# A change to a kernel

A Trainium2 kernel in raw Bass. Each change is traced through the code before it is run; then its result is given, and at the end why.

## The inputs

From the reference program:

~~~python
D_MODEL = 1024
BATCH = 1
SEQ = 512
DEPTH = 2
N_MIXERS = 3
POOL_WINDOWS = (2, 4, 8, 16)
POOL_GROUPS = len(POOL_WINDOWS)
POOL_GROUP_DIM = D_MODEL // POOL_GROUPS
SGU_CHUNK = 128
SGU_WIDTH = D_MODEL
SGU_HEAD_DIM = 128
SGU_HEADS = SGU_WIDTH // SGU_HEAD_DIM
MLA_HEADS = 16
MLA_Q_LORA = 256
MLA_KV_LORA = 128
MLA_NOPE = 128
MLA_ROPE = 64
MLA_V = 128
ROPE_THETA = 10000.0
Q_BLOCK = 128
D_FF = 4 * D_MODEL
RMS_EPS = 1e-6
LN_EPS = 1e-5
MAX_POS_OFFSET = 4096
N_POOL_LAYERS = len(range(0, DEPTH, N_MIXERS))
N_SGU_LAYERS = len(range(1, DEPTH, N_MIXERS))
N_MLA_LAYERS = len(range(2, DEPTH, N_MIXERS))
DEPTH_2 = 1
HEAD_DIM = 64
D_ATTN = D_MODEL // 2
D_RWKV = D_MODEL - D_ATTN
N_Q_HEADS = D_ATTN // HEAD_DIM
N_KV_HEADS = max(1, N_Q_HEADS // 4)
Q_PER_KV = N_Q_HEADS // N_KV_HEADS
D_KV = N_KV_HEADS * HEAD_DIM
WINDOW = 128
BLOCK = 128
N_BUCKETS = 32
MAX_DISTANCE = 128
N_RWKV_HEADS = D_RWKV // HEAD_DIM
LORA_DECAY = 64
LORA_ICLR = 64
LORA_GATE = 128
def setup_inputs(seed=0):
    out = dict(first_inputs(seed))
    for name, value in second_inputs(seed + 1).items():
        if name != "x":
            out[name + "_2"] = value
    return out
def setup_inputs(seed=0):
    import zlib
    import numpy as np
    out = dict(_drawn_inputs(seed))
    spreads = {}
    factors = {'sgu_ln_g': 2.818,
     'sgu_ln_b': 8.0,
     'norm_mix_post_2': 3.461,
     'norm_ffn_pre_2': 3.413,
     'norm_ffn_post_2': 4.987,
     'sinks_2': 8.0,
     'ln_x_g_2': 4.145,
     'ln_x_b_2': 4.465,
     'conv_b_2': 3.446}
    for name, (base, spread) in spreads.items():
        noise = np.random.default_rng([zlib.crc32(name.encode()), seed]).standard_normal(out[name].shape)
        drawn = base * np.exp(spread * noise) if base else spread * noise
        out[name] = __import__('jax').numpy.asarray(drawn.astype(out[name].dtype))
    for name, factor in factors.items():
        out[name] = (out[name] * factor).astype(out[name].dtype)
    return out
~~~

## The kernel

This version passes the check below. Parts that the changes do not touch are left out, as marked.

~~~python
import math
from contextlib import ExitStack
import numpy as np
import concourse.bass as bass
from concourse import mybir
F32 = mybir.dt.float32
FR = mybir.dt.float32r
ACT = mybir.ActivationFunctionType
ALU = mybir.AluOpType
AX = mybir.AxisListType.X
P = 128
D = 1024
# ... lines 13 to 57 left out
    at = np.arange(P + 16)[None, :]
# ... lines 59 to 74 left out
SLABS = {"mlp0": 0, "sgu_in": 41, "sgu_out": 49, "mlp1": 53, "proj": 94, "w_out": 104, "ffn": 108}
N_SLABS = 168
GROUPS = {"mlp0": 0, "sgu_in": 10, "sgu_out": 14, "mlp1": 16, "proj": 26, "w_out": 31, "ffn": 33}
# ... lines 78 to 114 left out
    earlier = [r for r in range(s) if raw_slot(r) == raw_slot(s)]
# ... lines 116 to 123 left out
    return sum(count for (q, j), count in ADA1_UNITS.items() if stage_slab("mlp0", q, j) <= s)
# ... lines 125 to 135 left out
    count = {"act": 0, "dve": 0}
# ... lines 137 to 165 left out
WIDE_EMPTIED = [(WIDE_EMPTIER[name], sum(WIDE_EMPTIER[n] == WIDE_EMPTIER[name] for n, _ in WIDE[:x + 1]))
                for x, (name, _) in enumerate(WIDE)]
ADA_ORDER = (2, 0, 3, 1, 4, 5, 6, 8, 7, 9, 10, 11)
ADA_SLOT = (0, 1, 2, 3, 0, 2, 1, 3, 0, 2, 1, 3)
ADA1_LOADS = 24
ADA_SUMMED = (4,) * 4 + (1,) * 6 + (8,) * 2
ADA_STEPS = [m + (1 < m < 8) for m in ADA_SUMMED]
# ... lines 173 to 185 stand in the diff
MILESTONE = {name: n + 1 for names in MILESTONES.values() for n, name in enumerate(names)}
MILESTONE_OF = {name: engine for engine, names in MILESTONES.items() for name in names}
class Sems:
    def __init__(self, nc):
        self.nc, self.handles = nc, {}
    def __call__(self, name):
        if name in MILESTONE_OF:
            name = f"{MILESTONE_OF[name]}_milestone"
# ... lines 194 to 199 stand in the diff
    def on(self, ins):
        ins.then_inc(self.sem, 1)
        self.n += 1
        return self.n
class Quartered:
    def __init__(self, place, tmp, stage, between=None, raw_more=None):
# ... lines 206 to 228 left out
class Places:
    def __init__(self, nc):
        def keep(name, shape, dt=F32):
            return nc.alloc_sbuf_tensor(name, shape, dt)
        self.xT = keep("xT", [P, DT, T])
# ... lines 234 to 237 left out
        self.gain = keep("gain", [P, 48])
        self.rstd_diag = keep("rstd_diag", [P, 4, P])
        self.rstd_rows = keep("rstd_rows", [P, 4])
        self.scale_rows = keep("scale_rows", [P, 2, 4])
        self.tmp = keep("tmp", [P, 2, T])
        self.sink = keep("sink", [P, 8])
        self.c_act = keep("c_act", [P, DT])
        self.mean_ones = keep("mean_ones", [P, P])
        self.ones = keep("ones", [P, P])
        self.eps = keep("eps", [P, 3])
# ... lines 248 to 250 left out
        self.bank = nc.alloc_psum_tensor("bank", [P, 8, 512], F32)
        def stage(to, side=None):
# ... lines 253 to 263 left out
        ring = rings(0)
# ... lines 265 to 284 left out
        self.h_hi = place("h_hi", [P, DT, T], FR)
        self.h_lo = place("h_lo", [P, DT, T], FR)
# ... lines 287 to 296 left out
        self.sq_c = place("sq_c", [P, 4, T])
# ... lines 298 to 302 left out
        self.g_hi = place("g_hi", [P, DT, T], FR)
        self.g_lo = place("g_lo", [P, DT, T], FR)
# ... lines 305 to 316 left out
        self.scale = place("scale", [P, T])
# ... lines 318 to 339 left out
        self.bias = place_brief("bias", [P, 8, 256])
# ... lines 341 to 357 left out
        self.rows = place_s("rows", [P, 2, 3, 2, 2, 64])
# ... lines 359 to 377 left out
        w_hi = place("w_hi1", [P, 2, 4, 512], FR)
# ... lines 379 to 387 left out
        ring = rings(2)
# ... lines 389 to 393 left out
        self.conv = place("conv", [P, 2, T])
        s.close()
# ... lines 396 to 401 stand in the diff
        self.x_rows2 = self.xT[:, :, :].rearrange("p (n k) t -> p n (k t)", n=4)
        self.post_g, self.pre_g = (self.bT[:, 2 * q:2 * q + 2].rearrange("p i t -> p (i t)") for q in range(2))
        self.first_rstd = self.rstd_diag[:, :, :].rearrange("p j t -> p (j t)")
    def ring(self, s):
        hi, lo = self.rings[0 if s < SLABS["w_out"] else 1 if s < SLABS["ffn"] else 2]
        slot = s % 2 if s < SLABS["w_out"] else (s - SLABS["w_out"]) % 2
        return hi[slot], lo[slot]
# ... lines 409 to 422 left out
    def modv(self, layer, part, k):
        a = 54 * layer + 8 * part + k
        return self.mod[:, a:a + 1]
LAST_APART = (NORM_MIX1, NORM_MLP1)
LAST_ORDER = ((0, 0), (0, 1), (0, 2), (0, 3), (1, 2), (1, 3), (1, 0), (1, 1))
def additions(norm):
    return 6 if norm in LAST_APART else 7
def added(norm, k):
    return "dve_added", sum(additions(n) for n in ADDED_ON_DVE[:ADDED_ON_DVE.index(norm)]) + k
# ... lines 432 to 516 left out
        slot, place, before = raw_slot(s), m.raw_place(s), raw_before(s)
        if s in (4, 5):
            sy.wait_ge(sem("normed_lo"), 8)
            sy.wait_ge(sem("x_moved"), 16)
        elif slot >= 2 and s == SLABS["mlp1"] + slot:
            sy.wait_ge(sem("slab_used"), SLABS["mlp1"])
# ... lines 523 to 525 left out
            sy.wait_ge(sem("hi_made"), before + 1)
            sy.wait_ge(sem("lo_made"), before + 1)
# ... lines 528 to 547 left out
            sy.wait_ge(sem("hi_made"), stage_slab("mlp0", 3, 0))
            sy.wait_ge(sem("lo_made"), stage_slab("mlp0", 3, 0))
# ... lines 550 to 558 left out
def tensor_program(te, t, m, sem):
    bank, ident, ones = m.bank, m.ident, m.ones
    halves = [slice(0, 64), slice(64, 128)]
    def in_halves(out, stationary, moving, start, stop):
        for rr in halves:
            mm = te.matmul(out[rr], stationary[:, rr], moving, start=start, stop=stop, skip_group_check=True)
        return mm
    def emptied(group, n):
        engine, count = EMPTIED[group][n]
        te.wait_ge(sem(f"{engine}_emptied"), count)
    def slab(s, group, hi, lo, first, last, before_k=None, before_n=None, weights_stationary=True, k_outer=False, after_n=None, before_tile=None, after_k=None, b=0):
        w_hi, w_lo = m.ring(s)
        te.wait_ge(sem("hi_made"), s + 1)
        te.wait_ge(sem("lo_made"), s + 1)
        order = [(n, k) for k in range(4) for n in range(4)] if k_outer else [(n, k) for n in range(4) for k in range(4)]
        for n, k in order:
# ... lines 575 to 581 left out
            if weights_stationary:
                three = ((w_hi[:, k, tile], hi[:, k]), (w_hi[:, k, tile], lo[:, k]),
                         (w_lo[:, k, tile], hi[:, k]))
            else:
                three = ((hi[:, k, tile], w_hi[:, k]), (hi[:, k, tile], w_lo[:, k]),
# ... lines 587 to 593 stand in the diff
                after_n(n)
            if after_k and n == 3 and k < 3:
                after_k(k)
        mm.then_inc(sem("slab_used"), 1)
    def product(stage, q, name, block, b, before, start=True):
        s = product_slab(stage, q, name)
        st, slot = m.quartered[stage], BLOCK_SLOT[block.partition("_")[0]]
        w_hi, w_lo = m.ring(s)
        te.wait_ge(sem("hi_made"), s + 1)
        te.wait_ge(sem("lo_made"), s + 1)
        te.wait_ge(sem("block_hi"), block_count(stage, q, block))
        te.wait_ge(sem("block_lo"), block_count(stage, q, block))
        for n in range(2):
            before(n)
            tile = slice(P * n, P * n + P)
            for k in range(4):
                hi, lo = st.hi[:, slot, k, tile], st.lo[:, slot, k, tile]
                for j, (x, w) in enumerate(((hi, w_hi), (hi, w_lo), (lo, w_hi))):
                    mm = te.matmul(bank[:, b + n], x, w[:, k], start=start and k == 0 and j == 0, stop=k == 3 and j == 2,
                                   skip_group_check=True)
            if n == 0 and (stage, q, name) == ("ffn", 3, "a22"):
                mm.then_inc(sem("tile_full"), 1)
        mm.then_inc(sem("slab_used"), 1)
    def products(stage, q, last_group):
        def updated(q, name):
            def before(n):
# ... lines 620 to 633 left out
    def keep_busy(s, times, b=6):
        w_hi = m.ring(s)[0]
        te.wait_ge(sem("hi_made"), s + 1)
        for _ in range(times):
            te.matmul(bank[:, b], w_hi[:, 0, 0:P], w_hi[:, 0], start=True, stop=True)
    def norm_mean(norm, squares):
        name, count = added(norm, additions(norm))
        te.wait_ge(sem(name), count)
        apart = norm in LAST_APART
        for j in range(4):
            mm = in_halves(bank[:, 4, j:j + 1], squares[:, 3, P * j:P * j + P], m.mean_ones[:, 0:1], j == 0, not apart)
        if apart:
            te.wait_ge(sem("squared"), 8 * norm + 8)
            for j in range(4):
                mm = in_halves(bank[:, 4, j:j + 1], squares[:, 0, P * j:P * j + P], m.mean_ones[:, 0:1], False, True)
        mm.then_inc(sem("meaned"), 1)
    def norm_spread(norm):
        te.wait_ge(sem("diag_made"), norm + 1)
# ... lines 652 to 659 stand in the diff
        mm = te.transpose(bank[:, 7, P * j:P * j + P], m.vec_rows[:, j], ident)
    mm.then_inc(sem("vec_turned"), 1)
    te.wait_ge(sem("bands_in"), 16)
    te.wait_ge(sem("set_up"), MILESTONE["set_up"])
    te.matmul(bank[:, 4, 0:64].rearrange("p (g t) -> p g t", g=4), ones[:, :], m.bands[:, 0, :, 0:16],
              start=True, stop=True).then_inc(sem("band_summed"), 1)
# ... lines 666 to 678 left out
    def ada_rows(i):
        slot = ADA_SLOT[i]
        if i == 0:
            te.wait_ge(sem("silu_made"), MILESTONE["silu_made"])
# ... lines 683 to 686 left out
        for k in range(first, 8):
            strip = slice(32 * (k % 4), 32 * (k % 4) + 32)
            mm = te.matmul(bank[strip, 6 + i % 2], m.c_wide[:, k], m.ada_ring[:, slot, k], start=k < first + 4, stop=k >= 4,
                           skip_group_check=True)
# ... lines 691 to 741 left out
    te.wait_ge(sem("rel_masked"), MILESTONE["rel_masked"])
    te.wait_ge(sem("band_sums_copied"), MILESTONE["band_sums_copied"])
    te.matmul(bank[0:8, 4, 0:384], m.rel[:, :], m.buckets[:, :], start=True, stop=True).then_inc(sem("looked_up"), 1)
# ... lines 745 to 753 left out
    te.wait_ge(sem("table_made"), MILESTONE["table_made"])
# ... lines 755 to 758 left out
    mm.then_inc(sem("meaned"), 1)
# ... lines 760 to 769 left out
    def mlp(layer, norm):
# ... lines 771 to 782 left out
        for q in range(4):
            for g in range(2):
                group, s = g0 + 2 * q + g, stage_slab(stage, q, 2 * g)
                starting = layer == 0 and q + g == 0
                for k in range(2):
                    def before_n(n):
# ... lines 789 to 794 left out
                    def before_k(kk):
                        normed(norm, 4 * k + kk)
                    def after_n(n):
                        if q == plain and g == 0:
                            for o in turned.get((k, n), ()):
                                rows_back(layer, o)
# ... lines 801 to 808 stand in the diff
            if q < plain:
                products(stage, q, g0 + 2 * q + 1)
        for g in range(2):
            group, s = g0 + 8 + g, stage_slab(stage, plain, 4 + 2 * g)
            for k in range(2):
                def before_n(n):
                    emptied(group - 1, n)
                def before_k(kk):
                    te.wait_ge(sem("u_hi_made"), 8 * layer + 4 * k + kk + 1)
                    te.wait_ge(sem("u_lo_made"), 8 * layer + 4 * k + kk + 1)
                def after_n(n):
# ... lines 820 to 843 left out
    def two_slabs(name, g, hi, lo, before_k=None, weights_stationary=True, k_outer=False, beside=None):
        group, s = GROUPS[name] + g, SLABS[name] + 2 * g
        for k in range(2):
            def before_n(n):
                emptied(group - 1, n)
            def wait_k(kk):
                before_k(4 * k + kk)
            def after_n(n):
                if beside:
                    beside(k, n)
            slab(s + k, group, hi[:, 4 * k:4 * k + 4], lo[:, 4 * k:4 * k + 4], k == 0, k == 1,
                 wait_k if before_k else None, before_n, weights_stationary, k_outer and k == 0, after_n)
            after_n(3)
# ... lines 857 to 863 stand in the diff
            for q in range(2):
                mm = te.matmul(bank[:, 6 + q], ones[0:1, :], m.bs_row[0:1, 512 * q:512 * q + 512], start=True, stop=True)
            mm.then_inc(sem("bs_spread"), 1)
        elif (k, n) == (1, 1):
            te.wait_ge(sem("ws_masked"), MILESTONE["ws_masked"])
            te.wait_ge(sem("bs_copied"), MILESTONE["bs_copied"])
            for q in range(2):
                mm = te.matmul(bank[:, 6 + q], ones[:, :], m.wsT[:, 4 * q:4 * q + 4].rearrange("p h t -> p (h t)"), start=True, stop=True)
            mm.then_inc(sem("ws_summed"), 1)
# ... lines 873 to 891 left out
    two_slabs("sgu_in", 2, m.h_hi, m.h_lo)
    two_slabs("sgu_in", 3, m.h_hi, m.h_lo, beside=first_heads)
    ada1_sum(ADA1_LOADS)
# ... lines 895 to 906 stand in the diff
        te.wait_ge(sem("second_added"), 7)
        for j in range(4):
            mm = in_halves(bank[:, 4, 4 + j:5 + j], m.first_rstd[:, P * j:P * j + P], m.mean_ones[:, 0:1], True, True)
        mm.then_inc(sem("second_meaned"), 1)
    def scale_spread():
        te.wait_ge(sem("scale_diag"), MILESTONE["scale_diag"])
        te.matmul(m.rstd_bank, ones[:, :], m.first_rstd, start=True, stop=True).then_inc(sem("scale_spread"), 1)
    def first_spread():
        te.wait_ge(sem("scale_copied"), MILESTONE["scale_copied"])
# ... lines 916 to 921 left out
        te.wait_ge(sem("first_copied"), MILESTONE["first_copied"])
        for i in range(4):
            mm = te.matmul(bank[:, 4 + i], m.lora[0:64, P * i:P * i + P], m.zT[0:64, 0], start=True, stop=True)
        mm.then_inc(sem("decay_full"), 1)
    def rates():
        te.wait_ge(sem("decay_copied"), MILESTONE["decay_copied"])
        for i in range(4):
            mm = te.matmul(bank[:, 4 + i], m.lora[64:128, P * i:P * i + P], m.zT[64:128, 0], start=True, stop=True)
        mm.then_inc(sem("rates_full"), 1)
    def key_norms():
        te.wait_ge(sem("keys_squared"), MILESTONE["keys_squared"])
        te.wait_ge(sem("rates_copied"), MILESTONE["rates_copied"])
# ... lines 934 to 939 left out
        te.wait_ge(sem("key_norms_spread"), MILESTONE["key_norms_spread"])
# ... lines 941 to 959 left out
        group, s = GROUPS["proj"] + place, SLABS["proj"] + 2 * place
# ... lines 961 to 1018 left out
        tok = slice(P * j, P * j + P)
# ... lines 1020 to 1026 left out
        tok = slice(P * j, P * j + P)
# ... lines 1028 to 1072 left out
        b, at = s_at[c]
# ... lines 1074 to 1109 left out
        b, at = s_at[c]
        te.wait_ge(sem("pt_made"), u + 1)
        before = 2 * u if c else 2 * (u - 2) + 1
# ... lines 1113 to 1206 left out
        group, s = GROUPS["w_out"] + g, SLABS["w_out"] + 2 * g
# ... lines 1208 to 1231 left out
        w_hi, w_lo = m.ring(s)
        te.wait_ge(sem("hi_made"), s + 1)
        te.wait_ge(sem("lo_made"), s + 1)
# ... lines 1235 to 1248 left out
        mm.then_inc(sem("slab_used"), 1)
# ... lines 1250 to 1268 left out
def scalar_program(se, t, m, sem):
    bank = m.bank
# ... lines 1271 to 1276 left out
    def split_to(until):
        for s in range(made["slabs"], min(until + 1, N_SLABS)):
            stage, q, product = product_of(s)
            if product in ("s1", "s3"):
                se.wait_ge(sem("raw_added"), 64 * quarter(stage, q) + (32 if product == "s1" else 64))
            elif product in SUMMED_HERE:
                se.wait_ge(sem("sum_made"), 2 * quarter(stage, q) + (1 if product == "s2" else 2))
            else:
                se.wait_ge(sem(f"raw_in{raw_slot(s)}"), 32 * raw_loads(s))
            if s >= 2:
                se.wait_ge(sem("slab_used"), s - 1)
            se.activation(m.ring(s)[0], m.raw_place(s), ACT.Copy).then_inc(sem("hi_made"), 1)
            made["slabs"] = s + 1
    def emptied(group, n):
        engine, count = EMPTIED[group][n]
        se.wait_ge(sem(f"{engine}_emptied"), count)
    def full(last_slab, group, n):
        if n < 3:
            se.wait_ge(sem("tile_full"), 3 * group + n + 1)
        else:
            se.wait_ge(sem("slab_used"), last_slab + 1)
    def square(norm, k, src, squares):
        if k >= 4:
            name, count = added(norm, k - 3)
            se.wait_ge(sem(name), count)
        place = squares[:, (k - 1) % 3] if k else squares[:, 3]
        se.activation(place, src, ACT.Square).then_inc(sem("squared"), 1)
    def root(norm):
        se.wait_ge(sem("meaned"), norm + 1)
# ... lines 1306 to 1312 stand in the diff
                ins = se.activation(hi[:, k], m.tmp[:, k % 2], ACT.Copy)
            ins.then_inc(sem("normed_hi"), 1)
    se.dma_start(m.bands[:, :, :, :].rearrange("p b g t -> p (b g t)"), t["bands"]).then_inc(sem("bands_in"), 16)
    se.wait_ge(sem("vec_ready"), MILESTONE["vec_ready"])
    se.activation(m.c_act[:, :], m.vec[:, VEC_AT["c"]:VEC_AT["c"] + 8], ACT.Silu)
    se.activation(m.c_wide[:, :, 0], m.vec[:, VEC_AT["c"]:VEC_AT["c"] + 8], ACT.Silu).then_inc(sem("silu_made"), 1)
    se.wait_ge(sem("set_up"), MILESTONE["set_up"])
# ... lines 1320 to 1324 left out
    se.activation(m.x_ms[:, :], m.x_ms[:, :], ACT.Sqrt, scale=1.0 / D, bias=m.eps[:, 0:1]).then_inc(sem("x_rooted"), 1)
# ... lines 1326 to 1328 left out
    se.wait_ge(sem("band_summed"), MILESTONE["band_summed"])
    se.activation(m.band_sums[:, :, :].rearrange("p g t -> p (g t)"), bank[:, 4, 0:64], ACT.Copy).then_inc(sem("band_sums_copied"), 1)
# ... lines 1331 to 1335 left out
            se.wait_ge(sem("looked_up"), MILESTONE["looked_up"])
            se.activation(m.table[:, :], bank[0:8, 4, 0:384], ACT.Copy).then_inc(sem("table_made"), 1)
# ... lines 1338 to 1348 left out
            se.wait_ge(sem("slab_used"), product_slab(stage, q, {"t3": "s1", "t4": "a11"}[name]) + 1)
        elif q:
            se.wait_ge(sem("slab_used"), product_slab(stage, q - 1, "a22") + 1)
# ... lines 1352 to 1365 left out
    def mlp(layer, norm, next_norm, h_shift):
        stage = f"mlp{layer}"
        s0, g0, st = SLABS[stage], GROUPS[stage], m.quartered[stage]
# ... lines 1369 to 1379 stand in the diff
                s, group = stage_slab(stage, q, 2 * g), g0 + 2 * q + g
                def relu(n):
                    full(s + 1, group, n)
# ... lines 1383 to 1385 left out
                def squared(n):
# ... lines 1387 to 1391 left out
                        se.wait_ge(sem("slab_used"), product_slab(stage, q - 1, "a22") + 1)
# ... lines 1393 to 1456 left out
        se.activation(m.pooled[:, k], m.xT[:, k], ACT.Square).then_inc(sem("squared"), 1)
# ... lines 1458 to 1467 left out
        s, group = SLABS["sgu_in"] + 2 * g, GROUPS["sgu_in"] + g
        split_to(s + 1)
        if g == 1:
            se.wait_ge(sem("bs_spread"), MILESTONE["bs_spread"])
# ... lines 1472 to 1485 left out
    for g in range(2):
        s = SLABS["sgu_out"] + 2 * g
        for k in range(2):
            split_to(s + k + 1)
            if g and k == 0:
# ... lines 1491 to 1499 stand in the diff
    root(NORM_FINAL)
    se.wait_ge(sem("second_mean_scaled"), MILESTONE["second_mean_scaled"])
    se.activation(m.scale_rows[:, 1], m.scale_rows[:, 1], ACT.Sqrt, bias=m.eps[:, 0:1]).then_inc(sem("second_rooted"), 1)
    split_to(SLABS["proj"] + 2)
    se.wait_ge(sem("scale_spread"), MILESTONE["scale_spread"])
# ... lines 1505 to 1517 left out
    def keys_squared():
# ... lines 1519 to 1535 left out
    def empty(place, tiles):
        s, group = SLABS["proj"] + 2 * place, GROUPS["proj"] + place
        for n in tiles:
# ... lines 1539 to 1541 left out
            if place == 0:
                emptied(GROUPS["proj"], n)
                se.activation(dest[o], m.bT[:, n], ACT.Copy, scale=m.one_less[:, o - 6:o - 5]).then_inc(sem("shift_started"), 1)
            elif o < 6:
                se.activation(dest[o], bank[:, b], ACT.Copy, scale=0.125 if o < 4 else 1.0).then_inc(sem("act_emptied"), 1)
            else:
# ... lines 1548 to 1554 stand in the diff
    first = SLABS["proj"]
    for n in range(4):
        normed_hi((n,))
# ... lines 1558 to 1787 left out
def vector_program(ve, t, m, sem):
# ... lines 1789 to 1796 left out
    def split_to(until):
        for s in range(made["slabs"], min(until + 1, N_SLABS)):
            ve.wait_ge(sem("hi_made"), s + 1)
            hi, lo = m.ring(s)
            ve.tensor_tensor(lo, m.raw_place(s), hi.bitcast(F32), ALU.subtract).then_inc(sem("lo_made"), 1)
            made["slabs"] = s + 1
    def full(last_slab, group, n):
        if n < 3:
            ve.wait_ge(sem("tile_full"), 3 * group + n + 1)
        else:
            ve.wait_ge(sem("slab_used"), last_slab + 1)
    def emptied(group, n):
        engine, count = EMPTIED[group][n]
        ve.wait_ge(sem(f"{engine}_emptied"), count)
    def inverse_and_diagonal(norm):
        ve.wait_ge(sem("rooted"), norm + 1)
        n = own.on(ve.reciprocal(m.rstd_rows[:, :], m.rstd_rows[:, :]))
        ve.wait_ge(own.sem, n)
        ve.tensor_tensor(m.rstd_diag[:, :, :], ident.unsqueeze(1).broadcast_to([P, 4, P]),
                         m.rstd_rows[:, :].unsqueeze(2).broadcast_to([P, 4, P]), ALU.mult).then_inc(sem("diag_made"), 1)
    def add_square(norm, k, squares):
        before = 8 * norm + k + 1
        ve.wait_ge(sem("squared"), before)
        if k > 1:
            name, count = added(norm, k - 1)
# ... lines 1822 to 1828 stand in the diff
                ve.wait_ge(sem("normed_hi"), at + k - 1)
                ve.wait_ge(sem("normed_lo"), at + k - 1)
            ve.scalar_tensor_tensor(out=m.tmp[:, k % 2], in0=src[:, k], scalar=gain(k), in1=m.rstd_bank,
                                    op0=ALU.mult, op1=ALU.mult).then_inc(sem("scaled"), 1)
        scale(ks[0])
        for k in ks:
            if k + 1 in ks:
                scale(k + 1)
            ve.wait_ge(sem("scaled"), at + k + 1)
            ve.wait_ge(sem("normed_hi"), at + k + 1)
            if shift:
                ins = ve.scalar_tensor_tensor(out=lo[:, k], in0=m.tmp[:, k % 2], scalar=shift(k), in1=hi[:, k].bitcast(F32),
                                              op0=ALU.add, op1=ALU.subtract)
            else:
                ins = ve.tensor_tensor(lo[:, k], m.tmp[:, k % 2], hi[:, k].bitcast(F32), ALU.subtract)
            ins.then_inc(sem("normed_lo"), 1)
# ... lines 1845 to 2039 left out
    def mlp(layer, norm, next_norm, first_norm):
# ... lines 2041 to 2095 left out
        for g in range(2):
# ... lines 2097 to 2108 left out
            for n in range(4):
# ... lines 2110 to 2115 left out
                elif g and n:
                    add_square(next_norm, o - 1, sq)
        if layer:
            for o in range(4, 8):
# ... lines 2120 to 2128 stand in the diff
                                op0=ALU.mult, op1=ALU.subtract).then_inc(sem("gained_lo"), 1)
    def add_second_square(o):
        ve.wait_ge(sem("second_squared"), o + 1)
# ... lines 2132 to 2222 left out
    for g in range(2):
        s, group = SLABS["sgu_out"] + 2 * g, GROUPS["sgu_out"] + g
        for k in range(2):
            split_to(s + k + 1)
# ... lines 2227 to 2239 stand in the diff
    ve.wait_ge(sem("rooted"), NORM_FINAL + 1)
    n = own.on(ve.reciprocal(first_rows, m.rstd_rows[:, :]))
# ... lines 2242 to 2256 left out
    at = VEC_AT["rwkv_shift_mix_2"]
    ve.tensor_scalar(m.one_less[:, 0:14], m.vec[:, at:at + 14], -1.0, 1.0, ALU.mult, ALU.add).then_inc(sem("mix_complement"), 1)
    at = VEC_AT["k_a_2"]
# ... lines 2260 to 2262 left out
    def shift(place, tiles):
        for n in tiles:
            o, b = PROJ_TILES[place][n], 4 * (place == 4) + n
            if o >= 6:
                shifted["n"] += 1
                ve.wait_ge(sem("shift_started"), shifted["n"])
                ve.scalar_tensor_tensor(out=dest[o][:, 1:], in0=bank[:, b, 0:T - 1], scalar=m.col("rwkv_shift_mix_2", o - 6),
                                        in1=dest[o][:, 1:], op0=ALU.mult, op1=ALU.add).then_inc(sem("dve_emptied"), 1)
# ... lines 2271 to 2313 left out
    def r_decayed():
        for i in range(4):
            ve.wait_ge(sem("dve_emptied"), EMPTIED[GROUPS["proj"] + 3][i][1])
            ins = ve.tensor_tensor(m.rT[:, i], m.rT[:, i], m.cum[:, i], ALU.mult)
        ins.then_inc(sem("r_decayed"), 1)
    def inverses(high, low):
# ... lines 2320 to 2322 left out
        for r in range(high, low - 1, -1):
# ... lines 2324 to 2329 left out
            ins = ve.tensor_tensor(m.y[:, 0:r, r:32], m.y[:, 0:r, r:32], part, ALU.subtract)
# ... lines 2331 to 2335 left out
    def scaled_out(n):
        full(first + 1, GROUPS["proj"], n)
        ve.tensor_tensor(m.bT[:, n], bank[:, n], m.scale[:, :], ALU.mult).then_inc(sem("dve_emptied"), 1)
    def first_shift(n):
        o = PROJ_TILES[0][n]
        ve.wait_ge(sem("shift_started"), n + 1)
# ... lines 2342 to 2348 stand in the diff
            ve.wait_ge(sem("normed_lo"), at_scaled + k - 1)
        ve.scalar_tensor_tensor(out=m.tmp[:, k % 2], in0=m.xT[:, k], scalar=m.gain[:, 40 + k:41 + k], in1=m.scale[:, :],
                                op0=ALU.mult, op1=ALU.mult).then_inc(sem("scaled"), 1)
    def normed_lo(k):
        ve.wait_ge(sem("scaled"), at_scaled + k + 1)
# ... lines 2354 to 2713 left out
def gpsimd_program(ge, t, m, sem):
# ... lines 2715 to 2757 left out
    for q in range(QUARTERS["mlp1"]):
        add("mlp1", q, "s1", 1, 1)
        add("mlp1", q, "s3", 1, 0)
# ... lines 2761 to 2768 stand in the diff
    for part in range(2):
        gg = slice(16 * part, 16 * part + 16)
# ... lines 2771 to 2779 left out
    def unit_scaled(u):
# ... lines 2781 to 2786 left out
        for q, src in enumerate((m.kkT, m.bT)):
            ins = ge.tensor_tensor(m.kend[:, q].rearrange("p i (c s) -> p i c s", c=2),
# ... lines 2789 to 2871 left out
~~~

## The check

Each version is built for the chip and then run in the instruction-level simulator with its race detector on. The run must end, and the outputs must be finite and agree with the reference within bounds. A version can fail by a data race, a semaphore race, a deadlock, NaN or inf, wrong values, a read of memory that it has not written, or a refusal by the build. The simulator fills memory that was never written with NaN and refuses most reads of bytes that still belong to an earlier tile.

## Change 1, to the kernel above

~~~diff
--- before.py
+++ after.py
@@ -173,13 +173,13 @@
 NORM_MLP0, NORM_MIX1, NORM_MLP1, NORM_FINAL = range(4)
 ADDED_ON_DVE = (NORM_MIX1, NORM_MLP1, NORM_FINAL)
 NORM_PROJ = "proj"
-NORMED = {NORM_MLP0: 0, NORM_MIX1: 1, NORM_MLP1: 2, NORM_PROJ: 3}
+NORM_AT = {NORM_MLP0: 0, NORM_MIX1: 8, NORM_MLP1: 16, NORM_PROJ: 28}
 MILESTONES = {
-    "pe": ("vec_turned", "band_summed", "looked_up", "ws_turned", "bs_spread", "ws_summed", "second_meaned", "scale_spread", "decay_full", "rates_full",
+    "pe": ("vec_turned", "band_summed", "looked_up", "ws_turned", "bs_spread", "ws_summed", "half_full0", "half_full1", "half_full2", "half_full3", "half_meaned", "half_spread", "second_meaned", "scale_spread", "decay_full", "rates_full",
             "key_norms_full", "key_norms_turned"),
-    "act": ("silu_made", "x_rooted", "band_sums_copied", "table_made", "bs_copied", "v_rooted", "second_rooted", "scale_copied", "first_copied", "decay_copied", "rates_copied", "keys_squared",
+    "act": ("silu_made", "x_rooted", "band_sums_copied", "table_made", "bs_copied", "v_rooted", "half_squared4", "half_squared5", "half_squared6", "half_squared7", "half_rooted", "half_copied", "rest_copied", "second_rooted", "scale_copied", "first_copied", "decay_copied", "rates_copied", "keys_squared",
             "key_norms_rooted"),
-    "dve": ("rel_masked", "set_up", "vec_ready", "mix_gain0", "mix_gain1", "pool_gain0", "pool_gain1", "low_gain", "high_gain", "ws_masked", "second_mean_scaled", "scale_diag", "keys_scaled", "key_norms_spread", "kk_normed",
+    "dve": ("rel_masked", "set_up", "vec_ready", "mix_gain0", "mix_gain1", "pool_gain0", "pool_gain1", "low_gain", "high_gain", "ws_masked", "half_mixed4", "half_mixed5", "half_added4", "half_mixed6", "half_added5", "half_mixed7", "half_added6", "half_diag", "second_mean_scaled", "scale_diag", "keys_scaled", "key_norms_spread", "kk_normed",
             "a_decayed", "k_scaled", "r_decayed", "inverted", "state_cleared", "post_half", "last_half"),
     "pool": ("y_zeroed", "y_cleared", "xt_cleared", "half_set"),
 }
@@ -194,6 +194,8 @@
         if name not in self.handles:
             self.handles[name] = self.nc.alloc_semaphore(name)
         return self.handles[name]
+def reached(engine, sem, name):
+    engine.wait_ge(sem(name), MILESTONE[name])
 class Tally:
     def __init__(self, sem):
         self.sem, self.n = sem, 0
@@ -396,6 +398,7 @@
         self.last_g = self.tmp[:, :, :].rearrange("p a t -> p (a t)")
         self.ident = self.cst("ident")
         self.rstd_bank = self.bank[:, 5]
+        self.rstd_copy = self.rstd_diag[:, :, :].rearrange("p j t -> p (j t)")
         self.rT = self.ar[:, :, 1]
         self.kk = self.ar[:, :, 0]
         self.x_before = [a[:, 2 * q:2 * q + 2].rearrange("p i t -> p (i t)") for a in (self.kkT, self.vvT) for q in range(2)]
@@ -587,7 +590,7 @@
                          (lo[:, k, tile], w_hi[:, k]))
             for j, (x, y) in enumerate(three):
                 mm = te.matmul(bank[:, b + n], x, y, start=first and k == 0 and j == 0, stop=last and k == 3 and j == 2,
-                               skip_group_check=s == SLABS["ffn"] + 1)
+                               skip_group_check=s in (SLABS["mlp1"] + 1, SLABS["ffn"] + 1))
             if last and k == 3 and n < 3:
                 mm.then_inc(sem("tile_full"), 1)
             if after_n and k == 3 and n < 3:
@@ -652,8 +655,9 @@
         te.matmul(m.rstd_bank, ones[:, :], m.rstd_diag[:, :, :].rearrange("p j t -> p (j t)"),
                   start=True, stop=True).then_inc(sem("spread"), 1)
     def normed(norm, k):
-        te.wait_ge(sem("normed_hi"), 8 * NORMED[norm] + k + 1)
-        te.wait_ge(sem("normed_lo"), 8 * NORMED[norm] + k + 1)
+        at = NORM_AT[norm] + (4 if norm == NORM_MLP1 else 0)
+        te.wait_ge(sem("normed_hi"), at + k + 1)
+        te.wait_ge(sem("normed_lo"), at + k + 1)
     te.wait_ge(sem("ident_in"), 16)
     te.wait_ge(sem("vec_in"), 16)
     for j in range(4):
@@ -801,8 +805,11 @@
                     def after_k(kk):
                         if k == 0:
                             (lambda: ada_rows(8), lambda: (ada_sums(8), ada_rows(9)), lambda: ada_sums(9))[kk]()
+                    if layer and q + g + k == 0:
+                        mlp1_by_halves()
+                        continue
                     slab(s + k, group, m.h_hi[:, 4 * k:4 * k + 4], m.h_lo[:, 4 * k:4 * k + 4], k == 0, k == 1,
-                         before_k if q + g == 0 else None, before_n, k_outer=starting, after_n=after_n,
+                         before_k if q + g == 0 else None, before_n, k_outer=starting or layer == 1 and q + g == 0, after_n=after_n,
                          after_k=after_k if starting else None)
                     after_n(3)
                     slab_done(s + k)
@@ -857,7 +864,7 @@
     def spatial_weights(k, n):
         if (k, n) == (0, 3):
             te.wait_ge(sem("ws_in"), 32)
-            te.wait_ge(sem("scaled"), 8 * NORMED[NORM_MIX1] + 8)
+            te.wait_ge(sem("scaled"), NORM_AT[NORM_MIX1] + 8)
             for hh in range(DT):
                 mm = te.transpose(bank[:, 4 + hh // 4, P * (hh % 4):P * (hh % 4) + P], m.ws[:, hh], ident)
             mm.then_inc(sem("ws_turned"), 1)
@@ -895,12 +902,90 @@
     mix_head(4)
     mix_head(5)
     two_slabs("sgu_out", 0, m.g_hi, m.g_lo, gated, beside=last_heads)
-    two_slabs("sgu_out", 1, m.g_hi, m.g_lo)
-    keep_busy(SLABS["mlp1"], 8)
-    norm_mean(NORM_MLP1, m.sq_c)
-    keep_busy(SLABS["mlp1"], 6)
-    norm_spread(NORM_MLP1)
-    keep_busy(SLABS["mlp1"], 14)
+    def half_mean(h):
+        tokens = range(2 * h, 2 * h + 2)
+        to = bank[:, 4 if h else 0]
+        if h:
+            name, count = added(NORM_MLP1, additions(NORM_MLP1))
+            te.wait_ge(sem(name), count)
+        else:
+            reached(te, sem, "half_added6")
+        for j in tokens:
+            in_halves(to[:, j:j + 1], m.sq_c[:, 3, P * j:P * j + P], m.mean_ones[:, 0:1], j == 2 * h, False)
+        if h:
+            te.wait_ge(sem("squared"), 8 * NORM_MLP1 + 8)
+        else:
+            reached(te, sem, "half_squared7")
+        for j in tokens:
+            mm = in_halves(to[:, j:j + 1], m.sq_c[:, 0, P * j:P * j + P], m.mean_ones[:, 0:1], False, True)
+        mm.then_inc(sem("meaned" if h else "half_meaned"), 1)
+    def half_spread(h):
+        if h:
+            te.wait_ge(sem("diag_made"), NORM_MLP1 + 1)
+            to = bank[:, 5, 256:512]
+        else:
+            reached(te, sem, "half_diag")
+            to = bank[:, 1, 0:256]
+        te.matmul(to, ones[:, :], m.rstd_diag[:, 2 * h:2 * h + 2].rearrange("p j t -> p (j t)"),
+                  start=True, stop=True).then_inc(sem("spread" if h else "half_spread"), 1)
+    def sgu_out_by_halves():
+        group, s = GROUPS["sgu_out"] + 1, SLABS["sgu_out"] + 2
+        w_hi, w_lo = m.ring(s)
+        te.wait_ge(sem("hi_made"), s + 1)
+        te.wait_ge(sem("lo_made"), s + 1)
+        for h in range(2):
+            tok = slice(256 * h, 256 * h + 256)
+            for n in range(4):
+                tile = slice(P * n, P * n + P)
+                for k in range(4):
+                    for j, (a, b) in enumerate(((w_hi, m.g_hi), (w_hi, m.g_lo), (w_lo, m.g_hi))):
+                        mm = te.matmul(bank[:, 4 + n, tok], a[:, k, tile], b[:, k, tok], start=h == 0 and k == 0 and j == 0, stop=False,
+                                       skip_group_check=True)
+        mm.then_inc(sem("slab_used"), 1)
+        w_hi, w_lo = m.ring(s + 1)
+        te.wait_ge(sem("hi_made"), s + 2)
+        te.wait_ge(sem("lo_made"), s + 2)
+        for h in range(2):
+            tok = slice(256 * h, 256 * h + 256)
+            for n in range(4):
+                tile = slice(P * n, P * n + P)
+                if h:
+                    reached(te, sem, f"half_mixed{4 + n}")
+                for k in range(4):
+                    for j, (a, b) in enumerate(((w_hi, m.g_hi), (w_hi, m.g_lo), (w_lo, m.g_hi))):
+                        mm = te.matmul(bank[:, 4 + n, tok], a[:, k, tile], b[:, 4 + k, tok], start=False, stop=k == 3 and j == 2,
+                                       skip_group_check=True)
+                    if k == 3 and h == 0:
+                        mm.then_inc(sem(f"half_full{n}"), 1)
+                    elif k == 3 and n < 3:
+                        mm.then_inc(sem("tile_full"), 1)
+                    if (h, n, k) == (1, 0, 3):
+                        half_mean(0)
+                    elif (h, n, k) == (1, 2, 1):
+                        half_spread(0)
+        mm.then_inc(sem("slab_used"), 1)
+    def mlp1_by_halves():
+        s, at = SLABS["mlp1"], NORM_AT[NORM_MLP1]
+        w_hi, w_lo = m.ring(s)
+        te.wait_ge(sem("hi_made"), s + 1)
+        te.wait_ge(sem("lo_made"), s + 1)
+        reached(te, sem, "half_copied")
+        for h in range(2):
+            tok = slice(256 * h, 256 * h + 256)
+            for k in range(4):
+                te.wait_ge(sem("normed_hi"), at + 4 * h + k + 1)
+                te.wait_ge(sem("normed_lo"), at + 4 * h + k + 1)
+                for n in range(4):
+                    tile = slice(P * n, P * n + P)
+                    for j, (a, b) in enumerate(((w_hi, m.h_hi), (w_hi, m.h_lo), (w_lo, m.h_hi))):
+                        mm = te.matmul(bank[:, n, tok], a[:, k, tile], b[:, k, tok], start=h == 0 and k == 0 and j == 0, stop=False,
+                                       skip_group_check=True)
+                if (h, k) == (0, 0):
+                    half_mean(1)
+                elif (h, k) == (0, 1):
+                    half_spread(1)
+        mm.then_inc(sem("slab_used"), 1)
+    sgu_out_by_halves()
     mlp(1, NORM_MLP1)
     def two_means():
         norm_mean(NORM_FINAL, m.quartered["mlp1"].squares)
@@ -1306,7 +1391,7 @@
         se.activation(m.rstd_rows[:, :], bank[:, 4, 0:4], ACT.Sqrt, bias=m.eps[:, 0:1]).then_inc(sem("rooted"), 1)
     def normalise_hi(norm, hi, shift=None, ks=range(DT)):
         for k in ks:
-            se.wait_ge(sem("scaled"), 8 * NORMED[norm] + k + 1)
+            se.wait_ge(sem("scaled"), NORM_AT[norm] + k + 1)
             if shift:
                 ins = se.activation(hi[:, k], m.tmp[:, k % 2], ACT.Identity, bias=shift(k))
             else:
@@ -1369,11 +1454,13 @@
         sq, plain = st.squares, QUARTERS[stage]
         if layer == 0:
             split_to(0)
-        root(norm)
-        normalise_hi(norm, m.h_hi, h_shift, range(4))
         if layer == 0:
+            root(norm)
+            normalise_hi(norm, m.h_hi, h_shift, range(4))
             split_to(1)
-        normalise_hi(norm, m.h_hi, h_shift, range(4, 8))
+            normalise_hi(norm, m.h_hi, h_shift, range(4, 8))
+        else:
+            second_norm(norm, h_shift)
         split_to(s0 + 1)
         for q in range(4):
             for g in range(2):
@@ -1491,9 +1578,55 @@
                 for o in range(4):
                     emptied(GROUPS["sgu_out"], o)
                     square(NORM_MLP1, o, m.xT[:, o], m.sq_c)
-    for o in range(4, 8):
-        emptied(GROUPS["sgu_out"] + 1, o - 4)
-        square(NORM_MLP1, o, m.xT[:, o], m.sq_c)
+    def second_norm(norm, shift):
+        at, tokens = NORM_AT[norm], (slice(0, 256), slice(256, 512))
+        def half_square(h, k):
+            if h:
+                emptied(GROUPS["sgu_out"] + 1, k - 4)
+            else:
+                reached(se, sem, f"half_mixed{k}")
+            if h == 0 and k == 7:
+                reached(se, sem, "half_added4")
+            else:
+                name, count = added(norm, k - 3)
+                se.wait_ge(sem(name), count)
+            se.activation(m.sq_c[:, (k - 1) % 3, tokens[h]], m.xT[:, k, tokens[h]], ACT.Square).then_inc(
+                sem("squared" if h else f"half_squared{k}"), 1)
+        def half_root(h):
+            if h:
+                se.wait_ge(sem("meaned"), norm + 1)
+            else:
+                reached(se, sem, "half_meaned")
+            se.activation(m.rstd_rows[:, 2 * h:2 * h + 2], bank[:, 4 if h else 0, 2 * h:2 * h + 2], ACT.Sqrt,
+                          bias=m.eps[:, 0:1]).then_inc(sem("rooted" if h else "half_rooted"), 1)
+        def half_copy(h):
+            se.wait_ge(sem("scaled"), at + 4 * h + 1)
+            se.activation(m.rstd_copy[:, tokens[h]], bank[:, 5 if h else 1, tokens[h]], ACT.Copy).then_inc(
+                sem("rest_copied" if h else "half_copied"), 1)
+        def half_hi(h, k):
+            se.wait_ge(sem("scaled"), at + 4 * h + k + 1)
+            se.activation(m.h_hi[:, k, tokens[h]], m.tmp[:, k % 2, tokens[h]], ACT.Identity, bias=shift(k)).then_inc(sem("normed_hi"), 1)
+        for k in range(4, 8):
+            half_square(0, k)
+        half_root(0)
+        half_square(1, 4)
+        half_square(1, 5)
+        half_hi(0, 0)
+        half_copy(0)
+        half_square(1, 6)
+        half_hi(0, 1)
+        half_square(1, 7)
+        half_root(1)
+        half_hi(0, 2)
+        half_hi(0, 3)
+        half_hi(1, 0)
+        half_copy(1)
+        for k in range(1, 4):
+            half_hi(1, k)
+        split_to(SLABS["mlp1"] + 1)
+        for k in range(4, 8):
+            se.wait_ge(sem("scaled"), at + 4 + k + 1)
+            se.activation(m.h_hi[:, k], m.tmp[:, k % 2], ACT.Identity, bias=shift(k)).then_inc(sem("normed_hi"), 1)
     mlp(1, NORM_MLP1, NORM_FINAL, lambda k: m.modv(1, 3, k))
     split_to(SLABS["proj"] + 1)
     se.wait_ge(sem("second_meaned"), MILESTONE["second_meaned"])
@@ -1548,7 +1681,7 @@
                 se.activation(dest[o], bank[:, b], ACT.Copy, scale=m.one_less[:, o - 6:o - 5]).then_inc(sem("shift_started"), 1)
     def normed_hi(ks):
         for k in ks:
-            se.wait_ge(sem("scaled"), 8 * NORMED[NORM_PROJ] + k + 1)
+            se.wait_ge(sem("scaled"), NORM_AT[NORM_PROJ] + k + 1)
             if k % 4 == 0:
                 se.wait_ge(sem("slab_used"), first + k // 4 + 1)
             se.activation(m.h_hi[:, k], m.tmp[:, k % 2], ACT.Copy).then_inc(sem("normed_hi"), 1)
@@ -1822,7 +1955,7 @@
             ve.wait_ge(sem(name), count)
         ve.tensor_tensor(squares[:, 3], squares[:, 3], squares[:, (k - 1) % 3], ALU.add).then_inc(sem("dve_added"), 1)
     def normalise_lo(norm, src, lo, hi, gain, shift=None, ks=range(DT)):
-        at = 8 * NORMED[norm]
+        at = NORM_AT[norm]
         ve.wait_ge(sem("spread"), norm + 1)
         def scale(k):
             if k >= 2:
@@ -2120,9 +2253,105 @@
                 add_square(next_norm, o, sq)
                 add_second_square(o)
     def second_norm():
+        norm, at, tokens = NORM_MLP1, NORM_AT[NORM_MLP1], (slice(0, 256), slice(256, 512))
+        def half_mixed(h, o):
+            if h:
+                full(SLABS["sgu_out"] + 3, GROUPS["sgu_out"] + 1, o - 4)
+            else:
+                reached(ve, sem, f"half_full{o - 4}")
+            ve.scalar_tensor_tensor(out=m.xT[:, o, tokens[h]], in0=bank[:, o, tokens[h]], scalar=m.modv(1, 2, o), in1=m.xT[:, o, tokens[h]],
+                                    op0=ALU.mult, op1=ALU.add).then_inc(sem("dve_emptied" if h else f"half_mixed{o}"), 1)
+        def half_added(h, k):
+            if h:
+                ve.wait_ge(sem("squared"), 8 * norm + k + 1)
+                name, count = added(norm, k - 1)
+                ve.wait_ge(sem(name), count)
+            else:
+                reached(ve, sem, f"half_squared{k}")
+                name, count = added(norm, 3)
+                ve.wait_ge(sem(name), count)
+                if k > 4:
+                    reached(ve, sem, f"half_added{k - 1}")
+            ve.tensor_tensor(m.sq_c[:, 3, tokens[h]], m.sq_c[:, 3, tokens[h]], m.sq_c[:, (k - 1) % 3, tokens[h]], ALU.add).then_inc(
+                sem("dve_added" if h else f"half_added{k}"), 1)
+        def half_inverse(h):
+            if h:
+                ve.wait_ge(sem("rooted"), norm + 1)
+            else:
+                reached(ve, sem, "half_rooted")
+            rows = m.rstd_rows[:, 2 * h:2 * h + 2]
+            n = own.on(ve.reciprocal(rows, rows))
+            ve.wait_ge(own.sem, n)
+            ve.tensor_tensor(m.rstd_diag[:, 2 * h:2 * h + 2], ident.unsqueeze(1).broadcast_to([P, 2, P]),
+                             rows.unsqueeze(2).broadcast_to([P, 2, P]), ALU.mult).then_inc(sem("diag_made" if h else "half_diag"), 1)
+        def half_scale(h, k):
+            if k >= 2:
+                ve.wait_ge(sem("normed_hi"), at + 4 * h + k - 1)
+                ve.wait_ge(sem("normed_lo"), at + 4 * h + k - 1)
+            if k:
+                reached(ve, sem, "rest_copied" if h else "half_copied")
+                by = m.rstd_copy[:, tokens[h]]
+            elif h:
+                ve.wait_ge(sem("spread"), norm + 1)
+                by = bank[:, 5, tokens[h]]
+            else:
+                reached(ve, sem, "half_spread")
+                by = bank[:, 1, tokens[h]]
+            ve.scalar_tensor_tensor(out=m.tmp[:, k % 2, tokens[h]], in0=m.xT[:, k, tokens[h]], scalar=m.gain[:, 24 + k:25 + k], in1=by,
+                                    op0=ALU.mult, op1=ALU.mult).then_inc(sem("scaled"), 1)
+        def half_lo(h, k):
+            ve.wait_ge(sem("scaled"), at + 4 * h + k + 1)
+            ve.wait_ge(sem("normed_hi"), at + 4 * h + k + 1)
+            ve.scalar_tensor_tensor(out=m.h_lo[:, k, tokens[h]], in0=m.tmp[:, k % 2, tokens[h]], scalar=m.modv(1, 3, k),
+                                    in1=m.h_hi[:, k, tokens[h]].bitcast(F32), op0=ALU.add, op1=ALU.subtract).then_inc(sem("normed_lo"), 1)
+        def scale(k):
+            before = at + (8 if k < 6 else 4 + k - 1)
+            ve.wait_ge(sem("normed_hi"), before)
+            ve.wait_ge(sem("normed_lo"), before)
+            ve.scalar_tensor_tensor(out=m.tmp[:, k % 2], in0=m.xT[:, k], scalar=m.gain[:, 24 + k:25 + k], in1=m.rstd_copy,
+                                    op0=ALU.mult, op1=ALU.mult).then_inc(sem("scaled"), 1)
         ve.wait_ge(sem("gain_made"), 2)
-        inverse_and_diagonal(NORM_MLP1)
-        normalise_lo(NORM_MLP1, m.xT, m.h_lo, m.h_hi, lambda k: m.gain[:, 24 + k:25 + k], lambda k: m.modv(1, 3, k))
+        half_mixed(0, 4)
+        half_mixed(0, 5)
+        half_added(0, 4)
+        half_mixed(0, 6)
+        half_added(0, 5)
+        half_mixed(0, 7)
+        half_added(0, 6)
+        half_mixed(1, 4)
+        half_inverse(0)
+        half_mixed(1, 5)
+        half_added(1, 4)
+        half_scale(0, 0)
+        half_mixed(1, 6)
+        half_lo(0, 0)
+        half_scale(0, 1)
+        half_added(1, 5)
+        half_mixed(1, 7)
+        half_lo(0, 1)
+        half_added(1, 6)
+        half_scale(0, 2)
+        half_inverse(1)
+        half_lo(0, 2)
+        half_scale(0, 3)
+        half_lo(0, 3)
+        half_scale(1, 0)
+        half_lo(1, 0)
+        half_scale(1, 1)
+        half_scale(1, 2)
+        half_lo(1, 1)
+        half_scale(1, 3)
+        half_lo(1, 2)
+        half_lo(1, 3)
+        split_to(SLABS["mlp1"] + 1)
+        scale(4)
+        for k in range(4, 8):
+            if k < 7:
+                scale(k + 1)
+            ve.wait_ge(sem("scaled"), at + 4 + k + 1)
+            ve.wait_ge(sem("normed_hi"), at + 4 + k + 1)
+            ve.scalar_tensor_tensor(out=m.h_lo[:, k], in0=m.tmp[:, k % 2], scalar=m.modv(1, 3, k), in1=m.h_hi[:, k].bitcast(F32),
+                                    op0=ALU.add, op1=ALU.subtract).then_inc(sem("normed_lo"), 1)
     def gained_lo(o):
         ve.wait_ge(sem("gained_hi"), o + 1)
         ve.scalar_tensor_tensor(out=m.h_lo[:, o], in0=m.xT[:, o], scalar=m.gain[:, 40 + o:41 + o], in1=m.h_hi[:, o].bitcast(F32),
@@ -2227,13 +2456,10 @@
             if g and k == 0:
                 for o in range(1, 4):
                     add_square(NORM_MLP1, o, m.sq_c)
-        for n in range(4):
-            o = 4 * g + n
+        for n in range(4 if g == 0 else 0):
             full(s + 1, group, n)
-            ve.scalar_tensor_tensor(out=m.xT[:, o], in0=bank[:, n], scalar=m.modv(1, 2, o), in1=m.xT[:, o],
+            ve.scalar_tensor_tensor(out=m.xT[:, n], in0=bank[:, n], scalar=m.modv(1, 2, n), in1=m.xT[:, n],
                                     op0=ALU.mult, op1=ALU.add).then_inc(sem("dve_emptied"), 1)
-            if g and n:
-                add_square(NORM_MLP1, o - 1, m.sq_c)
     mlp(1, NORM_MLP1, NORM_FINAL, second_norm)
     split_to(SLABS["proj"] + 1)
     first_rows, rows = m.scale_rows[:, 0], m.scale_rows[:, 1]
@@ -2342,7 +2568,7 @@
         shifted["n"] += 1
         ve.scalar_tensor_tensor(out=dest[o][:, 1:], in0=m.bT[:, n, 0:T - 1], scalar=m.col("rwkv_shift_mix_2", o - 6),
                                 in1=dest[o][:, 1:], op0=ALU.mult, op1=ALU.add).then_inc(sem("first_shifted"), 1)
-    at_scaled = 8 * NORMED[NORM_PROJ]
+    at_scaled = NORM_AT[NORM_PROJ]
     def normed_scaled(k):
         if k >= 2:
             ve.wait_ge(sem("normed_hi"), at_scaled + k - 1)
@@ -2761,8 +2987,8 @@
     ge.wait_ge(sem("slab_used"), SLABS["proj"])
     ge.dma_start(m.lora[0:64, :], t["w_decay_up_2"]).then_inc(sem("lora_in"), 16)
     ge.dma_start(m.lora[64:128, :], t["w_iclr_up_2"]).then_inc(sem("lora_in"), 16)
-    ge.wait_ge(sem("normed_lo"), 8 * NORMED[NORM_PROJ] + 8)
-    ge.wait_ge(sem("normed_hi"), 8 * NORMED[NORM_PROJ] + 8)
+    ge.wait_ge(sem("normed_lo"), NORM_AT[NORM_PROJ] + 8)
+    ge.wait_ge(sem("normed_hi"), NORM_AT[NORM_PROJ] + 8)
     ge.dma_start(m.tmp[:, 1], t["w_gate_up_2"]).then_inc(sem("gate_in"), 16)
     ge.wait_ge(sem("exps_made"), 2)
     ge.tensor_copy(m.pc[:, :, :], m.cum[:, :, :].rearrange("p i (c s) -> p i c s", s=64)[:, :, :, 63]).then_inc(sem("decayed"), 1)
~~~

### Trace

1. Hunks in order.
 - `NORMED` becomes `NORM_AT` with starts 0, 8, 16, 28, and 6 PE, 7 ACT and 8 DVE milestones are added.
 - `reached` is a milestone wait.
 - `rstd_copy` is a view over all of `rstd_diag`.
 - `skip_group_check` also covers slab 54, and `normed` adds 4 for NORM_MLP1.
 - In PE `mlp`, slab 53 goes to `mlp1_by_halves` and slab 54 becomes k-outer.
 - PE group sgu_out 1 moves to banks 4-7 in token halves. Means use banks 0 and 4, spreads use banks 1 and 5, and `keep_busy` is removed.
 - ACT and DVE each get a split norm. The DVE emptying of sgu_out group 1 moves into `second_norm`.
 - The proj uses and the gpsimd waits take `NORM_AT`.

2. Do the milestone lists match issue order?
 - PE: `half_full0..3` come at h=0, `half_meaned` at (1,0,3), `half_spread` at (1,2,1). That is the list.
 - ACT: squares 4-7, root(0), copy(0), copy(1) match.
 - DVE: mixed4, mixed5, added4, mixed6, added5, mixed7, added6, then `half_diag` match.
 - `ws_masked`, `v_rooted` and `ws_summed` belong to the earlier spatial stage.

3. Counter totals.
 - `scaled`, `normed_hi` and `normed_lo` each rise by 8 halves (17 to 24), then 4 full tiles (25 to 28). Proj starts at 28.
 - PE `normed` for k=4 asks for 16+4+4+1=25, and for k=7 it asks for 28.
 - `squared` gets 4 full squares and 4 second-half squares, so 8. `dve_added` gets 3+3=6, which equals `additions(NORM_MLP1)`.
 - `meaned`, `rooted`, `diag_made` and `spread` rise once each. `tile_full` rises 3 times and `slab_used` twice for slabs 51 and 52. All counts agree.

4. Written bits, banks 4-7.
 - Only h=0, k=0, j=0 has `start`, which clears the whole bank's bits. Columns 256:512 then have clear bits, so their first h=1 matmul overwrites and the rest accumulate. Slab 52 uses `start=False` throughout.
 - `mlp1_by_halves` follows the same pattern in banks 0-3. Slab 54 then adds over 512 columns with `first` false.
 - `half_mean(0)` starts at j=0 in bank 0, and `half_mean(1)` at j=2 in bank 4. The neighbouring column overwrites. No live partial sum shares those banks.

5. Bank conflicts. Could DVE read bank 4 columns 0:256 while PE writes columns 256:512?
 - In slab 52, PE writes h=1 of tile n only after `reached(te, sem, f"half_mixed{4 + n}")`. During the h=0 pass, DVE reads a finished bank while PE is on a later one.
 - Bank 0 is written by `half_mean(0)` after `half_added6`, which follows the group 0 reads on DVE. ACT reads it in `half_root(0)`, and slab 53 waits `half_copied`, a later count on the same ACT counter.
 - Bank 1 is read by DVE, then by ACT after `scaled` at+1, then reused after `half_copied`.
 - Bank 4 is reused for the mean after added 6, behind `half_mixed(1,7)`. Bank 5 is reused after `diag_made`. ACT copies it only after `scaled` at+5.

6. Removed `emptied(group-1, n)` waits.
 - Group 1 no longer touches banks 0-3 in its main matmuls. It enters banks 4-7, of which the heads use 4 and 5. Group 0 passes `gated` for every head first, so the head outputs exist.
 - The body of `gated` and the bank of `ada1_sum` are not printed; no fault can be shown there.

7. The alias `rstd_copy`/`rstd_diag`.
 - `half_copy(0)` writes columns 0:256, which are diag rows 0:2. It waits `scaled` 17, which follows `half_spread`, so PE has finished reading them.
 - `half_inverse(1)` writes rows 2:4, which are disjoint. `half_copy(1)` replaces them after `spread`.
 - DVE `scale(4)` reads all 512 columns. The earlier `half_scale(1,1)` already waited `rest_copied`, and `half_scale(0,1)` waited `half_copied`.

8. Squares.
 - `half_square(0,4)` reuses slot 0 after addition 1. k=5 and k=6 wait additions 2 and 3, and k=7 waits `half_added4`.
 - For the second half, k=7 waits addition 4, which is `half_added(1,4)`.
 - The running sum's same-engine read-after-write is fenced by `half_added{k-1}` or `added(norm, k-1)`.
 - PE reads columns 0:256 while ACT and DVE write 256:512.

9. `tmp` reuse.
 - `half_scale(0,2)` waits 17, `half_scale(0,3)` waits 18, `half_scale(1,2)` waits 21 and `half_scale(1,3)` waits 22. `half_lo(1,1)` is issued before the last of these.
 - `scale(4)` and `scale(5)` wait 24, `scale(6)` waits 25 and `scale(7)` waits 26. Each frees the right slot.

10. Deadlock walk.
 - PE at (1,0,3) has already incremented `tile_full` when it waits `half_added6` and `half_squared7`. Both need only the h=0 results.
 - DVE passes `half_mixed(1,4)`. ACT roots on `half_meaned`, and DVE makes `half_diag`. PE reaches (1,2,1) and spreads.
 - DVE `half_scale(0,0)` releases ACT `half_hi(0,0)` and `half_copy(0)`. DVE `half_mixed(1,6)` releases ACT `half_square(1,6)`, and ACT `half_hi(0,1)` releases DVE `half_lo(0,1)`.
 - PE finishes slab 52. Slab 53's high part was split in the sgu_out loop, needing `slab_used` 52, which is slab 51's end.
 - PE (0,0) needs normed 17 and performs `half_mean(1)`. ACT roots before `half_hi(0,2)`. DVE `half_inverse(1)` needs only `half_scale(0,2)` before it.
 - PE (0,1) needs 18, already reached before that inverse, then spreads. DVE `half_scale(1,0)`, ACT `half_hi(1,0)` and `half_copy(1)`, then DVE `half_scale(1,1)` proceed.
 - Slab 54's split needs `slab_used` 53. No cycle appears.

11. The `continue` skips `after_n(3)` and `slab_done(53)`. `after_n` acts only when q equals `plain`, which is not 0 since mlp1 has products. The body of `slab_done` is not printed, so it stays open. The `gain_made` wait now precedes the mixing, and its producer is not printed either.

12. `h_hi` is now written while `sq_c` and `g_hi` are live. They are separately named places, but their offsets are in unprinted lines. Operands are legal: each vector op takes at most one PSUM tensor, every write is 4-byte, and N is 256 in the token-half matmuls.

13. Every printed chain closes. The riskiest new access is the copy into `rstd_diag`'s bytes, closed by `se.wait_ge(sem("scaled"), at + 4 * h + 1)`. What remains includes unprinted placement, `slab_done` and the group check. The expectation is that the version passes.

Verdict before the run: it passes the check (chance of passing: 77 in 100).

### Result

The version passed the check. It also gave the right result on a Trainium2 chip.

## Why change 1 passed

A near version failed with a data race:

~~~text
PsumBankConflict: PSUM bank conflict (core 0): PE WRITE(bank) and the earlier DVE READ(bank) both use PSUM bank 4, partitions 0-31, and nothing orders them: the earlier instruction is DVE instruction #537 and engine PE is only synchronized with DVE instructions through #532.
[cut]
~~~

From that version to this one:

~~~diff
--- before.py
+++ after.py
@@ -950,4 +950,6 @@
             for n in range(4):
                 tile = slice(P * n, P * n + P)
+                if h:
+                    reached(te, sem, f"half_mixed{4 + n}")
                 for k in range(4):
                     for j, (a, b) in enumerate(((w_hi, m.g_hi), (w_hi, m.g_lo), (w_lo, m.g_hi))):
@@ -1599,8 +1601,5 @@
                           bias=m.eps[:, 0:1]).then_inc(sem("rooted" if h else "half_rooted"), 1)
         def half_copy(h):
-            if h:
-                se.wait_ge(sem("spread"), norm + 1)
-            else:
-                reached(se, sem, "half_spread")
+            se.wait_ge(sem("scaled"), at + 4 * h + 1)
             se.activation(m.rstd_copy[:, tokens[h]], bank[:, 5 if h else 1, tokens[h]], ACT.Copy).then_inc(
                 sem("rest_copied" if h else "half_copied"), 1)
@@ -1613,6 +1612,6 @@
         half_square(1, 4)
         half_square(1, 5)
+        half_hi(0, 0)
         half_copy(0)
-        half_hi(0, 0)
         half_square(1, 6)
         half_hi(0, 1)
@@ -1621,6 +1620,7 @@
         half_hi(0, 2)
         half_hi(0, 3)
+        half_hi(1, 0)
         half_copy(1)
-        for k in range(4):
+        for k in range(1, 4):
             half_hi(1, k)
         split_to(SLABS["mlp1"] + 1)
@@ -2325,6 +2325,6 @@
         half_scale(0, 0)
         half_mixed(1, 6)
+        half_lo(0, 0)
         half_scale(0, 1)
-        half_lo(0, 0)
         half_added(1, 5)
         half_mixed(1, 7)
@@ -2337,6 +2337,6 @@
         half_lo(0, 3)
         half_scale(1, 0)
+        half_lo(1, 0)
         half_scale(1, 1)
-        half_lo(1, 0)
         half_scale(1, 2)
         half_lo(1, 1)
~~~

The riskiest place is the token split in banks 4-7. In slab 52, PE finishes columns 0:256 of bank `4 + n` and raises `half_full{n}`. DVE then reads those columns in `half_mixed(0, 4 + n)`, and PE later writes columns 256:512 of the same bank. Disjoint columns do not help: the Trainium skill's PSUM page says two engines in one bank and quadrant collide even at different addresses. The message applies the same rule.

The line that keeps it right is `reached(te, sem, f"half_mixed{4 + n}")` under `if h:`. DVE raises that milestone when its read completes, so PE's second-half write to the bank comes after it.

The near version lacked that line. It also let ACT's `half_copy` wait only for the spread, so that ACT and DVE could read bank 1 or 5 at once; the repair closes that too, but the message does not report it. The message names a PE write and an earlier DVE read in bank 4, partitions 0-31, with PE synchronized only through DVE #532 while the reader is #537. The pair is likely PE's (h=1, n=0) matmul against `half_mixed(0, 4)`, since the message names neither source line.

Later reuse is also closed. `half_mean(1)` writes bank 4 after `dve_added` reaches its sixth addition, which DVE issues after `half_mixed(1, 7)`. `half_spread(1)` writes bank 5 after `diag_made`. ACT's `half_copy` waits `se.wait_ge(sem("scaled"), at + 4 * h + 1)`, so its read of bank 1 or 5 follows DVE's read.

The trace in hindsight. The forecast was right. Step 5 decided it: it asked about disjoint columns of one bank and closed the question with the `half_mixed` wait, the line the near version lacked. Step 13 named another access, the copy into `rstd_diag`, as the riskiest; the run of the near version points to bank 4.

Step 10 has one false statement: `half_inverse(1)` "needs only `half_scale(0,2)` before it". It also waits `rooted` at `norm + 1`, which needs ACT's `half_root(1)` and so PE's `half_mean(1)`. No cycle follows, since PE reaches that mean after count 17.

Steps 6, 11 and 12 left `gated`, `ada1_sum`, `slab_done`, `gain_made` and buffer placement open as left out. The pass settles these for the checker, and the separate chip run gave the right result.

To carry over. When a matmul output is split by columns so that another engine drains one half while TensorE fills the other, check, for each PSUM bank, for a wait before TensorE's first write to the second half that follows the release of the first half, because disjoint columns of one bank and quadrant still collide.
